# A change to a kernel

A Trainium2 kernel in Tile. Each change is traced through the code before it is run; then its result is given, and at the end why.

## The inputs

From the reference program:

~~~python
D_MODEL = 1024
BATCH = 1
SEQ = 512
DEPTH = 1
DEC_BATCH = 8
DEC_SEQ = 8
PAST_LEN = 256
PAGE_SIZE = 128
HEAD_DIM = 64
HEADS_PER_GROUP = 4
ATTN_GROUPS = ((128, 1), (512, 4), (2048, 16))
N_GROUPS = len(ATTN_GROUPS)
GROUP_WIDTH = HEADS_PER_GROUP * HEAD_DIM
WIN_STEPS = 128
BLOCK = WIN_STEPS
D_CONV = D_MODEL // 2
CONV_W = 3
D_FF = 4 * D_MODEL
ROPE_THETA = 10000.0
ALPHA = (2.0 * DEPTH) ** 0.25
BETA = (8.0 * DEPTH) ** -0.25
LN_EPS = 1e-5
ATTN_SCALE = HEAD_DIM ** -0.5
N_IN = 3 * D_CONV + 3 * N_GROUPS * GROUP_WIDTH + 2 * D_MODEL
kernel_name = 'hybrid_shortconv_dilated_swa_decoder_step'
_drawn_inputs = setup_inputs
def setup_inputs(seed: int = 0) -> dict:
    key = jax.random.key(seed)
    ks = jax.random.split(key, 20)
    f32 = jnp.float32
    def nrm(k, shape, scale):
        return jax.random.normal(k, shape, f32) * scale
    def kv_cache(k, window):
        return nrm(k, (DEPTH, DEC_BATCH, min(window, PAST_LEN), 2, HEADS_PER_GROUP, HEAD_DIM), 1.0)
    col_scale = jnp.concatenate(
        [jnp.ones((2 * D_CONV,), f32), jnp.full((D_CONV,), BETA, f32)]
        + [jnp.concatenate([jnp.ones((2 * GROUP_WIDTH,), f32), jnp.full((GROUP_WIDTH,), BETA, f32)]) for _ in range(N_GROUPS)]
        + [jnp.ones((2 * D_MODEL,), f32)])
    return {
        'x_prompt': nrm(ks[0], (BATCH, SEQ, D_MODEL), 1.0),
        'x_sample': nrm(ks[1], (DEC_BATCH, DEC_SEQ, D_MODEL), 1.0),
        'state_conv': nrm(ks[2], (DEPTH, DEC_BATCH, CONV_W - 1, D_CONV), 1.0),
        'cache_kv_w128': kv_cache(ks[3], ATTN_GROUPS[0][0]),
        'cache_kv_w512': kv_cache(ks[4], ATTN_GROUPS[1][0]),
        'cache_kv_w2048': kv_cache(ks[5], ATTN_GROUPS[2][0]),
        'w_in': nrm(ks[6], (DEPTH, D_MODEL, N_IN), D_MODEL ** -0.5) * col_scale,
        'b_gate': nrm(ks[7], (DEPTH, 2 * D_MODEL), 0.02),
        'conv_w': nrm(ks[8], (DEPTH, CONV_W, D_CONV), CONV_W ** -0.5),
        'w_conv_out': nrm(ks[9], (DEPTH, D_CONV, D_MODEL), BETA * D_CONV ** -0.5),
        'w_attn_out': nrm(ks[10], (DEPTH, GROUP_WIDTH, D_MODEL), BETA * GROUP_WIDTH ** -0.5),
        'w_o': nrm(ks[11], (DEPTH, D_MODEL, D_MODEL), BETA * D_MODEL ** -0.5),
        'ln1_g': 1.0 + nrm(ks[12], (DEPTH, D_MODEL), 0.02),
        'ln1_b': nrm(ks[13], (DEPTH, D_MODEL), 0.02),
        'w_up': nrm(ks[14], (DEPTH, D_MODEL, D_FF), BETA * D_MODEL ** -0.5),
        'w_down': nrm(ks[15], (DEPTH, D_FF, D_MODEL), BETA * D_FF ** -0.5),
        'ln2_g': 1.0 + nrm(ks[16], (DEPTH, D_MODEL), 0.02),
        'ln2_b': nrm(ks[17], (DEPTH, D_MODEL), 0.02),
    }
def setup_inputs(seed=0):
    import zlib
    import numpy as np
    out = dict(_drawn_inputs(seed))
    spreads = {}
    factors = {'b_gate': 59.266,
     'w_attn_out': 3.166,
     'ln1_g': 7.927,
     'ln1_b': 7.384,
     'ln2_g': 8.176,
     'ln2_b': 8.219}
    for name, (base, spread) in spreads.items():
        noise = np.random.default_rng([zlib.crc32(name.encode()), seed]).standard_normal(out[name].shape)
        drawn = base * np.exp(spread * noise) if base else spread * noise
        out[name] = __import__('jax').numpy.asarray(drawn.astype(out[name].dtype))
    for name, factor in factors.items():
        out[name] = (out[name] * factor).astype(out[name].dtype)
    return out
~~~

## The kernel

This version passes the check below. Parts that the changes do not touch are left out, as marked.

~~~python
from contextlib import ExitStack
import numpy as np
import concourse.bass as bass
import concourse.tile as tile
from concourse import mybir
F32 = mybir.dt.float32
F32R = mybir.dt.float32r
AF = mybir.ActivationFunctionType
ALU = mybir.AluOpType
AX = mybir.AxisListType
PSUM = bass.MemoryType.PSUM
D = 1024
# ... lines 13 to 24 stand in the diff
NEW_AT = {0: 128, 1: 192, 2: 640}
C_ID, C_BG, C_CW, C_E, C_BM, C_ST, C_END = 0, 128, 144, 156, 188, 444, 508
def _kt(w):
    k, n = w.shape
    return w.reshape(k // 128, 128, n).transpose(1, 0, 2).reshape(128, -1)
def _units(inp):
    w_in = inp["w_in"][0]
    units = []
    for g in QK_ORDER:
        off = 1536 + 768 * g
        for part in (0, 256):
            w = w_in[:, off + part:off + part + 256].reshape(D, 4, 2, 32)
            units.append(_kt(w[:, :, 0].reshape(D, 128)))
            units.append(_kt(w[:, :, 1].reshape(D, 128)))
    for g in QK_ORDER:
        w = _kt(w_in[:, 1536 + 768 * g + 512:1536 + 768 * g + 768])
        units += [w[:, :1024], w[:, 1024:]]
    for j in range(4):
        for part in (1024, 512, 0):
            units.append(_kt(w_in[:, part + 128 * j:part + 128 * j + 128]))
    for j in range(8):
        for part in (3840, 4864):
            units.append(_kt(w_in[:, part + 128 * j:part + 128 * j + 128]))
        c = slice(128 * j, 128 * j + 128)
        units.append(np.concatenate([_kt(inp["w_conv_out"][0][:, c]), _kt(inp["w_attn_out"][0][:, c]),
                                     np.zeros((128, 256), np.float32)], 1))
    w_o = inp["w_o"][0]
    for c in range(2):
        for k in range(4):
            units.append(_kt(w_o[256 * k:256 * k + 256, 512 * c:512 * c + 512]))
    for q in range(4):
        for f in range(8 * q, 8 * q + 8):
            units.append(_kt(inp["w_up"][0][:, 128 * f:128 * f + 128]))
        for j in range(8):
            units.append(_kt(inp["w_down"][0][1024 * q:1024 * q + 1024, 128 * j:128 * j + 128]))
    return np.stack(units)
def _constants():
# ... lines 62 to 79 left out
    for nh in range(2):
# ... lines 81 to 89 left out
    ident = np.eye(128)
# ... lines 91 to 93 left out
def _lay_out(inp):
    rope, masks, ident, e, bm = _constants()
# ... lines 96 to 103 left out
    consts[:, C_ST:C_ST + 64] = inp["state_conv"][0].reshape(8, 2, 4, 128).transpose(3, 2, 0, 1).reshape(128, 64)
    gb = np.concatenate([inp[n][0] for n in ("ln1_g", "ln1_b", "ln2_g", "ln2_b")])
    c0, c1, c2 = (inp[n][0] for n in ("cache_kv_w128", "cache_kv_w512", "cache_kv_w2048"))
    c2 = c2.reshape(8, 16, 2, 8, 2, 4, 64)
    c2a = c2[:, :, 0].reshape(8, 128, 2, 4, 64)
    def keys(c, per):
        n, kk = c.shape[:2]
        k = c[:, :, 0].reshape(n // per, per, kk, 2, 128)
        return k.transpose(0, 4, 1, 3, 2).reshape(n // per, 128, -1)
# ... lines 113 to 122 stand in the diff
        "gb": np.broadcast_to(gb[None], (128, 4096)),
        "kc": kc,
        "vc": vc.reshape(8, 128, 1024),
        "c2b": c2[:, :, 1].reshape(128, 4096),
    }
_OUTS = {"y": (NT, D), "k_new": (3, 128, 2, NT), "v_new": (3, 128, 4, 256), "v_smp": (3, 64, 256), "ust": (128, 72),
         "kc_out": (8, 128, 1024), "vc_out": (8, 128, 1024), "c2b_out": (128, 4096)}
def _gather(o):
    y = o["y"]
    y_prompt = y[:512].reshape(4, 128, D).transpose(1, 0, 2).reshape(1, 512, D)
    y_sample = y[512:].reshape(8, 8, D)
# ... lines 134 to 154 left out
    kc, vc = o["kc_out"], o["vc_out"].reshape(8, 128, 4, 4, 64)
# ... lines 156 to 159 left out
    old = [np.stack([k0, v0], 2), np.stack([k1, v1], 2),
           np.concatenate([c2a, c2b], 2).reshape(8, 256, 2, 4, 64)]
    prompt, sample = [], []
    for g, (keep_p, drop) in enumerate(((128, 8), (512, 0), (512, 0))):
        kp, ks = new_keys(g)
        vp, vs = new_values(g)
        prompt.append(np.ascontiguousarray(np.stack([kp, vp], 1)[-keep_p:][None, None]))
        sample.append(np.ascontiguousarray(np.concatenate([old[g][:, drop:], np.stack([ks, vs], 2)], 1)[None]))
    return (np.ascontiguousarray(y_prompt), np.ascontiguousarray(y_sample), np.ascontiguousarray(conv_prompt),
            *prompt, np.ascontiguousarray(conv_sample), *sample)
class Stream:
# ... lines 171 to 177 stand in the diff
        while self.loaded <= min(u, N_UNITS - 1):
# ... lines 179 to 185 stand in the diff
        nc = self.nc
        while self.done <= min(u, N_UNITS - 1):
            v = self.done
# ... lines 189 to 202 stand in the diff
        self.now, self.jobs = 0.0, []
    def add(self, gen, delay=0.0):
        self.jobs.append([self.now + delay, gen])
    def tick(self, cost):
        self.now += cost
        for job in self.jobs:
            ready = job[0]
            if ready() if callable(ready) else ready <= self.now:
                self.step(job)
                return
# ... lines 213 to 224 left out
def decoder_step(tc, a):
    nc = tc.nc
    with ExitStack() as ctx:
        ctx.enter_context(tc.manual_schedule())
        _decoder_step(ctx, tc, nc, a)
def _decoder_step(ctx, tc, nc, a):
    V, S, G, T, Q = nc.vector, nc.scalar, nc.gpsimd, nc.tensor, nc.sync
    side = Side()
    def pool(name, where="left"):
        st = ExitStack()
        return st, st.enter_context(tc.tile_pool(name=name, bufs=1, side=where))
    cpool = ctx.enter_context(tc.tile_pool(name="consts", bufs=1, side="left"))
    staging = ctx.enter_context(tc.tile_pool(name="staging", bufs=1, side="left"))
    stream = Stream(nc, staging, a["wall"])
    con = cpool.tile([128, C_END], F32, tag="con", name="con")
# ... lines 240 to 251 stand in the diff
    Vs01 = atpool.tile([128, 256], F32, tag="Vs01", name="Vs01")
    Vs2 = atpool.tile([64, 256], F32, tag="Vs2", name="Vs2")
    stat = atpool.tile([128, 16, 16], F32, tag="stat", name="stat")
    sstat = atpool.tile([128, 4, 2], F32, tag="sstat", name="sstat")
# ... lines 256 to 296 stand in the diff
        return z[:, :, :NB], [z[:, 0, :NB], z[:, 1, :NB]]
    def s_tile(name):
        return ps.tile([128, 512], F32, tag="s", name=name, bufs=2)
    def split_into(hi, lo, src):
        S.copy(hi, src)
        V.tensor_tensor(lo, src, hi.bitcast(F32), ALU.subtract)
    qk = {}
    P1 = P[:, 0:2048].rearrange("p (r h k) -> p r h k", r=4, h=4)
    P2 = P[:, 2048:4096].rearrange("p (r h k) -> p r h k", r=4, h=4)
    P0 = [P[:, 4096:4608].rearrange("p (h k) -> p h k", h=4)]
# ... lines 307 to 313 left out
    def scores_residue(g):
        q, k = qk[g]
        Pg, Mg = (P1, M1) if g == 1 else (P2, M2)
        mask = masks[:, 128 + 128 * g:256 + 128 * g]
        for r in range(0, 4, 2):
            banks = [s_tile(f"s{g}_{r}_{i}") for i in range(2)]
            for i in range(4):
                cols = slice(128 * (r + i // 2), 128 * (r + i // 2) + 128)
                for hh in range(2):
                    T.matmul(banks[hh][:, 128 * i:128 * i + 128], lhsT=seg(q, hh, i % 2, cols), rhs=seg(k, hh, i % 2, cols),
                             start=True, stop=True, skip_group_check=True)
            for hh in range(2):
                V.tensor_tensor(Pg[:, r:r + 2, hh::2].rearrange("p r h k -> p (r h) k"),
                                banks[hh].rearrange("p (i k) -> p i k", i=4),
                                mask.unsqueeze(1).broadcast_to((128, 4, 128)), ALU.add)
            V.tensor_reduce(Mg[:, r:r + 2], Pg[:, r:r + 2], AX.X, ALU.max)
            yield 3.0
        progress["scores"] += 1
    def scores_block():
        q, k = qk[0]
        for b in range(4):
            nk = 128 if b == 0 else 256
            mask = masks[:, 256 - nk:256].unsqueeze(1).broadcast_to((128, 2, nk))
            banks = [s_tile(f"s0_{b}_{i}") for i in range(2)]
            for pair in range(2):
                for hh in range(2):
                    T.matmul(banks[hh][:, nk * pair:nk * pair + nk], lhsT=seg(q, hh, pair, slice(128 * b, 128 * b + 128)),
                             rhs=seg(k, hh, pair, slice(128 * b + 128 - nk, 128 * b + 128)),
                             start=True, stop=True, skip_group_check=True)
            for hh in range(2):
                V.tensor_tensor(P0[b][:, hh::2], banks[hh][:, :2 * nk].rearrange("p (h k) -> p h k", h=2), mask, ALU.add)
            V.tensor_reduce(M0[:, b], P0[b], AX.X, ALU.max)
            yield 3.0
        progress["scores"] += 1
    kc_first = {1: 0, 2: 4, 0: 6}
    def scores_sample(g):
        q, k = qk[g]
        for h in range(4):
            G.tensor_copy(QB[64 * (h % 2):64 * (h % 2) + 64, h // 2, :, 8 * h:8 * h + 8],
# ... lines 353 to 358 stand in the diff
            s = s_tile(f"ss{g}_{nh}")
            for pair in range(2):
                for n4 in range(4):
                    n = 4 * nh + n4
                    i = kc_first[g] + n // per
                    kt = kc_tiles[i].rearrange("p (n a k) -> p n a k", n=per, a=2)
                    T.matmul(s[32 * n4:32 * n4 + 32, :nkeys], lhsT=QB[:, pair, n, :], rhs=kt[:, n % per, pair, :],
                             start=(pair == 0), stop=(pair == 1), skip_group_check=True)
            yield 0.5
            for pair in range(2):
                for n4 in range(4):
                    T.matmul(s[32 * n4:32 * n4 + 32, nkeys:nkeys + 64], lhsT=QB[:, pair, 4 * nh + n4, :],
                             rhs=k[:, pair, 512:576], start=(pair == 0), stop=(pair == 1), skip_group_check=True)
            V.tensor_tensor(Ps[:, nh, old:old + nkeys], s[:, :nkeys], masks[:, moff:moff + nkeys], ALU.add)
            mnew = masks[:, 1024 + 192 * nh + 64 * g:1024 + 192 * nh + 64 * g + 64]
# ... lines 374 to 382 stand in the diff
        for r in range(4):
            for b in range(4):
                V.tensor_copy(dst[32 * b:32 * b + 32, r, :], src[32 * r:32 * r + 32, b, :])
    flags = {}
    def softmax_sample():
        V.tensor_reduce(sstat[:, 0, :], Ps, AX.X, ALU.max)
        V.tensor_scalar(sstat[:, 1, :], sstat[:, 0, :], -0.125, None, op0=ALU.mult)
        for nh in range(2):
            S.activation(Ps[:, nh, :], Ps[:, nh, :], AF.Exp, bias=sstat[:, 1, nh:nh + 1], scale=0.125,
                         accum_out=sstat[:, 2, nh:nh + 1])
        yield 3.0
        V.reciprocal(sstat[:, 3, :], sstat[:, 2, :])
        for nh in range(2):
# ... lines 396 to 438 left out
    ya = []
    def values_prompt():
        for pair in range(2):
            ya.append(ps.tile([128, 512], F32, tag=f"ya{pair}", name=f"ya{pair}"))
        todo = [(g, r, r) for g in (1, 2) for r in range(4)] + [(0, b, c) for b in range(4) for c in range(max(b - 1, 0), b + 1)]
        held = []
        def products(item):
            n, g, at, c, pt = item
# ... lines 447 to 454 left out
        for n, (g, at, c) in enumerate(todo):
# ... lines 456 to 460 left out
            for h in range(4):
                if g:
                    src = (P1 if g == 1 else P2)[:, at, h, :]
                else:
                    first = 0 if at == 0 or c == at - 1 else 128
                    src = P0[at][:, h, first:first + 128]
# ... lines 467 to 469 left out
            held.append((n, g, at, c, pt))
            yield 0.0
            if len(held) > 1:
                products(held.pop(0))
                yield 0.0
        products(held.pop(0))
        for pair in range(2):
            split_into(yahl[:, 0, pair, :512], yahl[:, 1, pair, :512], ya[pair])
        yield 0.0
    vc_tiles = {}
    def load_vc(n):
# ... lines 481 to 492 stand in the diff
                T.transpose(s[:, 128 * c:128 * c + 128], chunks[c], ident)
            pt = cvpool.tile([128, 4, 128], F32, tag="pt", name=f"pstb{nh}", bufs=3)
            evac(0, pt, s.rearrange("p (h q) -> p h q", h=4))
            yield 0.5
            s2 = s_tile(f"psn{nh}")
            T.transpose(s2[:, 0:128], p[:, 128:256], ident)
            T.transpose(s2[:64, 128:256], p[:, 640:704], ident)
# ... lines 500 to 506 stand in the diff
            yield 0.0
            for c in range(4):
                for n4 in range(4):
                    n = 4 * nh + n4
                    T.matmul(o[32 * n4:32 * n4 + 32, :256], lhsT=pt[:, c, 32 * n4:32 * n4 + 32],
                             rhs=vc_tiles[n][:, 256 * c:256 * c + 256], start=False, stop=(c == 3), skip_group_check=True)
                if c == 1:
                    yield 0.0
# ... lines 515 to 521 stand in the diff
            z = s_tile(f"sy{nh}")
            for pair in range(2):
                T.matmul(z[:, 32 * pair:32 * pair + 32], lhsT=om[:, 128 * pair:128 * pair + 128], rhs=con[:, C_E:C_E + 32],
                         start=True, stop=True, skip_group_check=True)
            c = slice(512 + 32 * nh, 544 + 32 * nh)
            split_into(yahl[:, 0, :, c], yahl[:, 1, :, c], z[:, :64].rearrange("p (a b) -> p a b", a=2))
            yield 0.5
    flat = lambda ap: ap.rearrange("p b n -> p (b n)")
    def blocked(dst, p, q, op):
        dst, p, q = flat(dst), flat(p), flat(q)
        V.tensor_tensor(dst[:, :512].rearrange("p (b r i) -> p r b i", b=4, r=4),
                        p[:, :512].rearrange("p (r b i) -> p r b i", r=4, b=4),
# ... lines 534 to 555 stand in the diff
                G.tensor_tensor(t[0], t[0], t[2], ALU.subtract)
                G.tensor_tensor(t[1], t[1], t[3], ALU.add)
                rotated = t[0:2]
            else:
                blocked(t[3], t[0], t[2], ALU.subtract)
                V.tensor_tensor(t[0], zB, rope[:, 0], ALU.mult)
                blocked(t[2], t[1], t[0], ALU.add)
                rotated = (t[3], t[2])
            for h in range(4):
# ... lines 565 to 583 stand in the diff
                def stat_of(s):
                    return xhl[:, s, k, 128 * t:128 * t + rows]
                for n, (xs, ws) in enumerate(PASSES):
                    T.matmul(out, lhsT=stat_of(xs), rhs=wk[:, ws, kk:kk + 256],
                             start=(k == 0 and n == 0), stop=(k == 7 and n == 2), skip_group_check=True)
                side.tick(0.34)
# ... lines 590 to 600 stand in the diff
                S.copy(Vs2, out)
        Q.dma_start(a["v_new"][g], Vp[:, g])
# ... lines 603 to 610 stand in the diff
        load_vc(n)
    G.dma_start(a["c2b_out"], a["c2b"])
# ... lines 613 to 619 stand in the diff
        hh = cvpool.tile([128, 2, NB], F32, tag="hh", name=f"hh{j}")
        S.copy(hh, z)
        z, zs = z_tile(f"zc{j}")
        f_tile(stream.get(u + 1), xhl, 8, zs)
        uu = cvpool.tile([128, 2, NB], F32, tag="uu", name=f"uu{j}")
        V.tensor_tensor(uu, z, hh, ALU.mult)
        uf = flat(uu)
        us = uf[:, 512:576].rearrange("p (n t) -> p n t", n=8)
        G.tensor_copy(ust[:, j, 0:2], uf[:, 256:512].rearrange("p (r i) -> p r i", r=2)[:, :, 127])
        G.tensor_copy(ust[:, j, 2:18].rearrange("p (n t) -> p n t", n=8), us[:, :, 6:8])
        yt = cvpool.tile([128, NT], F32, tag="yt", name=f"yt{j}")
        w0, w1, w2 = (con[:, C_CW + 3 * j + i:C_CW + 3 * j + i + 1] for i in range(3))
        V.tensor_scalar(yt, uf, w2, None, op0=ALU.mult)
# ... lines 633 to 653 left out
    side.drain()
# ... lines 655 to 659 left out
    for j in range(8):
        sg = []
        for i in range(2):
# ... lines 663 to 668 left out
            sg.append(t)
        w = stream.get(u)
        u += 1
        m = []
        for i, (x, nk, w0) in enumerate(((ychl, 4, 0), (yahl, 2, 512))):
            z, zs = z_tile(f"zm{j}{i}")
            f_tile(w, x, nk, zs, w0)
            t = gtpool.tile([128, 2, NB], F32, tag=f"m{i}", name=f"m{j}{i}")
            V.tensor_tensor(t, z, sg[i], ALU.mult)
            m.append(t)
        mm = gtpool.tile([128, 2, NB], F32, tag="mm", name=f"mm{j}")
# ... lines 680 to 709 stand in the diff
            k = 2 * kk + i
            for m, (xs, ws) in enumerate(PASSES):
                T.matmul(out, lhsT=mxhl[:, xs, k, 128 * t:128 * t + n], rhs=w[:, ws, 512 * i:512 * i + 512],
                         start=(k == 0 and m == 0), stop=(k == 7 and m == 2), skip_group_check=True)
    def o_add(out, t, c):
# ... lines 715 to 727 stand in the diff
            s = t_tile(f"x1t{t}{h}")
            s4 = s.rearrange("p (j q) -> p j q", j=4)[:, :, :n]
            for j in range(4):
                c = 128 * (4 * h + j)
                T.transpose(s4[:, j, :], R[:n, t, c:c + 128], ident[:n, :n])
            d = slice(128 * t, 128 * t + n)
            split_into(x1hl[:, 0, 4 * h:4 * h + 4, d], x1hl[:, 1, 4 * h:4 * h + 4, d], s4)
    outs = [b_tile(f"o0{t}")[:rows[t], :] for t in range(5)]
    for kk in range(4):
        w = stream.get(u)
# ... lines 738 to 834 stand in the diff
    arrays = {f"in_{n}": np.ascontiguousarray(v) for n, v in _lay_out({n: np.asarray(v) for n, v in inputs.items()}).items()}
    nc = bacc.Bacc("TRN2", target_bir_lowering=False, num_devices=1)
    aps = {n[3:]: nc.dram_tensor(n, v.shape, F32, kind="ExternalInput").ap() for n, v in arrays.items()}
    for n, shape in _OUTS.items():
        aps[n] = nc.dram_tensor(f"out_{n}", shape, F32, kind="ExternalOutput").ap()
# ... lines 840 to 842 left out
    return _gather({n: np.asarray(r[f"out_{n}"]) for n in _OUTS})
~~~

## The check

Each version is built for the chip and then run in the instruction-level simulator with its race detector on. The run must end, and the outputs must be finite and agree with the reference within bounds. A version can fail by a data race, a semaphore race, a deadlock, NaN or inf, wrong values, a read of memory that it has not written, or a refusal by the build. The simulator fills memory that was never written with NaN and refuses most reads of bytes that still belong to an earlier tile. Tile gives a tile its slot at its first write; tiles of one tag take their slots in the order in which the code first writes them, while other ready work may be reordered; a deadlock over slots is found when the kernel is built.

## Change 1, to the kernel above

~~~diff
--- before.py
+++ after.py
@@ -13,12 +13,13 @@
 NT = 576
 NB = 288
 NEG = -1.0e30
+CUT = 704
 ALPHA = 2.0 ** 0.25
 EPS = 1e-5
+FB = (slice(0, 256), slice(256, NT))
 QK_ORDER = (1, 2, 0)
 N_UNITS = 126
-SPLIT_AHEAD = 3
-LOAD_AHEAD = 7
+FIRST_O = 54
 COST_K = 0.74
 GKEYS = {0: 128, 1: 256, 2: 128}
 OLD_AT = {0: 0, 1: 256, 2: 512}
@@ -113,10 +114,13 @@
     kc = np.concatenate([keys(c1, 2), keys(c2a, 4), keys(c0, 4)])
     vc = np.stack([c0[:, :, 1].reshape(8, 128, 256), c1[:, :128, 1].reshape(8, 128, 256),
                    c1[:, 128:, 1].reshape(8, 128, 256), c2a[:, :, 1].reshape(8, 128, 256)], 2)
+    units = _units(inp)
+    start = np.concatenate([x.T.reshape(8, 128, NT).transpose(1, 0, 2),
+                            *(units[i].reshape(128, 8, 128) for i in range(2))], 2)
     return {
-        "xT": x.T.reshape(8, 128, NT).transpose(1, 0, 2),
+        "start": start,
         "xr": x,
-        "wall": _units(inp),
+        "wall": units[2:],
         "rope": rope,
         "masks": masks,
         "consts": consts,
@@ -171,7 +175,8 @@
     def __init__(self, nc, pool, wall):
         self.nc, self.pool, self.wall = nc, pool, wall
         self.raw, self.hl = {}, {}
-        self.loaded = self.done = 0
+        self.loaded = self.done = 2
+        self.more = None
     def width(self, u):
         return 768 if 30 <= u < 54 and (u - 30) % 3 == 2 else 1024
     def load_to(self, u):
@@ -179,7 +184,7 @@
             v = self.loaded
             t = self.pool.tile([128, 1024], F32, tag="raw", name=f"raw{v}", bufs=4)
             w = self.width(v)
-            self.nc.sync.dma_start(t[:, :w], self.wall[v][:, :w])
+            self.nc.sync.dma_start(t[:, :w], self.wall[v - 2][:, :w])
             self.raw[v] = t
             self.loaded += 1
     def split_to(self, u):
@@ -189,14 +194,22 @@
             self.load_to(v)
             w = self.width(v)
             raw = self.raw.pop(v)
-            hl = self.pool.tile([128, 2, 1024], F32R, tag="hl", name=f"hl{v}", bufs=5)
+            hl = self.tile(v)
             nc.scalar.copy(hl[:, 0, :w], raw[:, :w])
             nc.vector.tensor_tensor(hl[:, 1, :w], raw[:, :w], hl[:, 0, :w].bitcast(F32), ALU.subtract)
             self.hl[v] = hl
             self.done += 1
+    def tile(self, v):
+        if v >= FIRST_O and (v - FIRST_O) % 8 >= 5:
+            return self.more.tile([128, 2, 1024], F32R, tag="hx", name=f"hl{v}", bufs=3)
+        return self.pool.tile([128, 2, 1024], F32R, tag="hl", name=f"hl{v}", bufs=5)
+    def prepare(self, u, ahead=None):
+        if ahead is None:
+            ahead = 3 if u < FIRST_O else 6
+        self.split_to(u + ahead)
+        self.load_to(u + ahead + 3)
     def get(self, u, ahead=None):
-        self.split_to(u + (SPLIT_AHEAD if ahead is None else ahead))
-        self.load_to(u + LOAD_AHEAD)
+        self.prepare(u, ahead)
         return self.hl.pop(u)
 class Side:
     def __init__(self):
@@ -240,12 +253,11 @@
     ident = con[:, C_ID:C_ID + 128]
     half = cpool.tile([128, 8], F32, tag="half", name="half")
     x_stack, xpool = pool("xpool")
-    at_stack, atpool = pool("attn")
+    at_stack, atpool = pool("attn", "right")
     qk_stack, qkpool = pool("qk")
     ps_stack = ExitStack()
     ps = ps_stack.enter_context(tc.tile_pool(name="ps", bufs=1, space=PSUM))
     xhl = xpool.tile([128, 2, 8, NT], F32R, tag="xhl", name="xhl")
-    yahl = xpool.tile([128, 2, 2, NT], F32R, tag="yahl", name="yahl")
     P = atpool.tile([128, 7680], F32, tag="P", name="P")
     Ps = atpool.tile([128, 2, 704], F32, tag="Ps", name="Ps")
     Vp = atpool.tile([128, 3, 4, 256], F32, tag="Vp", name="Vp")
@@ -256,41 +268,44 @@
     rope = qkpool.tile([128, 2, 2, NB], F32, tag="rope", name="rope")
     masks = qkpool.tile([128, 1408], F32, tag="masks", name="masks")
     QB = qkpool.tile([128, 2, 8, 32], F32, tag="QB", name="QB")
-    xraw = P[:, :8 * NT].rearrange("p (k n) -> p k n", k=8)
-    stream.load_to(0)
-    for blk in range(2):
-        for k4 in range(2):
-            ks, cs = slice(4 * k4, 4 * k4 + 4), slice(NB * blk, NB * blk + NB)
-            Q.dma_start(xraw[:, ks, cs], a["xT"][:, ks, cs])
-        if blk == 0:
-            stream.load_to(1)
+    raw = P[:, :8 * 832].rearrange("p (k n) -> p k n", k=8)
+    first = [stream.tile(0), stream.tile(1)]
+    for k in range(8):
+        Q.dma_start(raw[:, k, :], a["start"][:, k, :])
     stream.load_to(2)
     Q.dma_start(rope, a["rope"].rearrange("p c (b n) -> p c b n", b=2))
+    stream.load_to(5)
     Q.dma_start(con, a["consts"])
     Q.dma_start(masks, a["masks"])
     G.memset(QB, 0.0)
     G.memset(half, -0.5)
-    stream.split_to(0)
-    for blk in range(2):
-        for k4 in range(2):
-            ks, cs = slice(4 * k4, 4 * k4 + 4), slice(NB * blk, NB * blk + NB)
-            S.copy(xhl[:, 0, ks, cs], xraw[:, ks, cs])
-            V.tensor_tensor(xhl[:, 1, ks, cs], xraw[:, ks, cs], xhl[:, 0, ks, cs].bitcast(F32), ALU.subtract)
+    for k in range(8):
+        parts = [(xhl[:, 0, k, :], xhl[:, 1, k, :], raw[:, k, :NT])]
+        for i in range(2):
+            c = slice(128 * k, 128 * k + 128)
+            parts.append((first[i][:, 0, c], first[i][:, 1, c], raw[:, k, NT + 128 * i:NT + 128 * i + 128]))
+        for hi, _, src in parts:
+            S.copy(hi, src)
+        for hi, lo, src in parts:
+            V.tensor_tensor(lo, src, hi.bitcast(F32), ALU.subtract)
+    stream.split_to(2)
     kc_tiles = {}
     def load_kc(i):
-        t = qkpool.tile([128, 1024], F32, tag="kc", name=f"kc{i}", bufs=3)
+        t = qkpool.tile([128, 1024], F32, tag="kc", name=f"kc{i}", bufs=6)
         Q.dma_start(t, a["kc"][i])
         kc_tiles[i] = t
     def store_kc(i):
         Q.dma_start(a["kc_out"][i], kc_tiles[i])
     PASSES = ((0, 0), (0, 1), (1, 0))
+    def f_step(w, x, nk, z, w0, k):
+        for n, (ws, xs) in enumerate(PASSES):
+            for blk in range(2):
+                T.matmul(z[blk], lhsT=w[:, ws, w0 + 128 * k:w0 + 128 * k + 128],
+                         rhs=x[:, xs, k, NB * blk:NB * blk + NB],
+                         start=(k == 0 and n == 0), stop=(k == nk - 1 and n == 2), skip_group_check=True)
     def f_tile(w, x, nk, z, w0=0):
         for k in range(nk):
-            for n, (ws, xs) in enumerate(PASSES):
-                for blk in range(2):
-                    T.matmul(z[blk], lhsT=w[:, ws, w0 + 128 * k:w0 + 128 * k + 128],
-                             rhs=x[:, xs, k, NB * blk:NB * blk + NB],
-                             start=(k == 0 and n == 0), stop=(k == nk - 1 and n == 2), skip_group_check=True)
+            f_step(w, x, nk, z, w0, k)
             side.tick(COST_K)
     def z_tile(name):
         z = ps.tile([128, 2, 512], F32, tag="z", name=name, bufs=2)
@@ -353,6 +368,8 @@
                           q[64 * (h % 2):64 * (h % 2) + 64, h // 2, 512:576].rearrange("p (n t) -> p n t", n=8))
         yield 1.0
         nkeys, old, new = GKEYS[g], OLD_AT[g], NEW_AT[g]
+        for i in range(kc_first[g], kc_first[g] + (4 if g == 1 else 2)):
+            store_kc(i)
         moff = 512 + (0, 128, 384)[g]
         per = 2 if g == 1 else 4
         for nh in range(2):
@@ -374,9 +391,8 @@
             V.tensor_tensor(Ps[:, nh, new:new + 64], s[:, nkeys:nkeys + 64], mnew, ALU.add)
             lo = kc_first[g] + 4 * nh // per
             for i in range(lo, lo + 4 // per):
-                store_kc(i)
-                if i + 3 < 8:
-                    load_kc(i + 3)
+                if i + 6 < 8:
+                    load_kc(i + 6)
             yield 1.5
         progress["scores"] += 1
     def swap(dst, src):
@@ -481,12 +497,19 @@
         t = cvpool.tile([128, 1024], F32, tag="vc", name=f"vc{n}", bufs=4)
         Q.dma_start(t, a["vc"][n])
         vc_tiles[n] = t
+    def store_vc(nh):
+        for n in range(4 * nh, 4 * nh + 4):
+            Q.dma_start(a["vc_out"][n], vc_tiles[n])
     def values_sample():
+        store_vc(0)
         while "ps" not in flags:
             yield lambda: "ps" in flags
         yield 3.0
         for nh in range(2):
             p = Ps[:, nh, :]
+            if nh == 1:
+                yield 10.0
+                store_vc(1)
             chunks = [p[:, 0:128], p[:, 256:384], p[:, 384:512], p[:, 512:640]]
             s = s_tile(f"pst{nh}")
             for c in range(4):
@@ -500,7 +523,7 @@
             pn = cvpool.tile([128, 4, 128], F32, tag="pt", name=f"pnb{nh}", bufs=3)
             V.tensor_copy(pn[:, 0, :], s2[:, 0:128])
             V.tensor_copy(pn[:64, 1, :], s2[:64, 128:256])
-            yield 1.0
+            yield 3.0
             o = s_tile(f"so{nh}")
             T.matmul(o[:, :256], lhsT=pn[:, 0, :], rhs=Vs01, start=True, stop=False, skip_group_check=True)
             T.matmul(o[:, :256], lhsT=pn[:64, 1, :], rhs=Vs2, start=False, stop=False, skip_group_check=True)
@@ -515,7 +538,6 @@
             om = cvpool.tile([128, 256], F32, tag="om", name=f"om{nh}")
             V.tensor_tensor(om, o[:, :256], con[:, C_BM:C_BM + 256], ALU.mult)
             for n in range(4 * nh, 4 * nh + 4):
-                Q.dma_start(a["vc_out"][n], vc_tiles[n])
                 if nh == 0:
                     load_vc(n + 4)
             yield 1.0
@@ -534,22 +556,28 @@
                         q[:, :512].rearrange("p (r b i) -> p r b i", r=4, b=4), op)
         V.tensor_tensor(dst[:, 512:], p[:, 512:], q[:, 512:], op)
     u = 0
-    for i in range(3):
-        load_kc(i)
     for gi, g in enumerate(QK_ORDER):
         tiles = []
         for part in range(2):
             dst = qkpool.tile([128, 2, NT], F32, tag="qk"[part], name=f"{'qk'[part]}{g}", bufs=2)
             tiles.append(dst)
             zA, zAs = z_tile(f"zA{g}{part}")
-            f_tile(stream.get(u), xhl, 8, zAs)
+            if u == 0:
+                zB, zBs = z_tile("zB_first")
+                for k in range(8):
+                    for w, z in ((first[0], zAs), (first[1], zBs)):
+                        f_step(w, xhl, 8, z, 0, k)
+            else:
+                f_tile(stream.get(u), xhl, 8, zAs)
             u += 1
             t = [qkpool.tile([128, 2, NB], F32, tag=f"rt{i}", name=f"rt{g}{part}{i}") for i in range(4)]
             V.tensor_tensor(t[0], zA, rope[:, 0], ALU.mult)
             V.tensor_tensor(t[1], zA, rope[:, 1], ALU.mult)
-            zB, zBs = z_tile(f"zB{g}{part}")
-            f_tile(stream.get(u), xhl, 8, zBs)
+            if u > 1:
+                zB, zBs = z_tile(f"zB{g}{part}")
+                f_tile(stream.get(u), xhl, 8, zBs)
             u += 1
+            stream.prepare(u)
             V.tensor_tensor(t[2], zB, rope[:, 1], ALU.mult)
             if g:
                 V.tensor_tensor(t[3], zB, rope[:, 0], ALU.mult)
@@ -565,19 +593,19 @@
                 for i in range(2):
                     lo = 64 * (h % 2) + 32 * i
                     Q.dma_start(dst[lo:lo + 32, h // 2, :], flat(rotated[i][32 * h:32 * h + 32]))
+            for i in {(1, 0): (0, 1), (1, 1): (2, 3), (2, 0): (4, 5)}.get((g, part), ()):
+                load_kc(i)
         Q.dma_start(a["k_new"][g], tiles[1])
         qk[g] = tiles
-        side.add(scores_residue(g) if g else scores_block(), 8.0)
-        side.add(scores_sample(g), 8.0)
+        side.add(scores_residue(g) if g else scores_block(), 14.0)
+        side.add(scores_sample(g), 14.0)
     for g in QK_ORDER:
         w = [stream.get(u), stream.get(u + 1, 2)]
         u += 2
-        z = None
         for t in range(5):
-            if t % 2 == 0:
-                z = ps.tile([128, 2, 512], F32, tag="z", name=f"v{g}{t}", bufs=2)
             rows = 128 if t < 4 else 64
-            out = z[:rows, t % 2, :256]
+            bank = ps.tile([128, 512], F32, tag=f"ya{(t + g) % 2}", name=f"v{g}{t}")
+            out = bank[:rows, :256]
             for k in range(8):
                 wk = w[k // 4]
                 kk = 256 * (k % 4)
@@ -590,11 +618,8 @@
             if t < 4 and g:
                 S.copy(Vp[:, g, t, :], out)
             elif t < 4:
-                if t % 2 == 0:
-                    vr = qkpool.tile([128, 2, NB], F32, tag=f"rt{t // 2}", name=f"vr{t}")
-                S.copy(vr[:, t % 2, :256], out)
                 for b in range(4):
-                    Q.dma_start(Vp[32 * t:32 * t + 32, 0, b, :], vr[32 * b:32 * b + 32, t % 2, :256])
+                    S.copy(Vp[32 * t:32 * t + 32, 0, b, :], out[32 * b:32 * b + 32, :])
             elif g < 2:
                 S.copy(Vs01[64 * g:64 * g + 64, :], out)
             else:
@@ -603,8 +628,9 @@
         Q.dma_start(a["v_smp"][g], Vs01[64 * g:64 * g + 64, :] if g < 2 else Vs2)
     side.drain()
     qk_stack.close()
+    yc_stack, ycpool = pool("yc")
     cv_stack, cvpool = pool("cv")
-    yc_stack, ycpool = pool("yc", "right")
+    yahl = ycpool.tile([128, 2, 2, NT], F32R, tag="yahl", name="yahl")
     ychl = ycpool.tile([128, 2, 4, NT], F32R, tag="ychl", name="ychl")
     ust = cvpool.tile([128, 4, 18], F32, tag="ust", name="ust")
     for n in range(4):
@@ -613,7 +639,7 @@
     side.add(softmax_prompt())
     side.add(softmax_sample())
     side.add(values_prompt())
-    side.add(values_sample())
+    side.add(values_sample(), 8.0)
     for j in range(4):
         z, zs = z_tile(f"zh{j}")
         f_tile(stream.get(u), xhl, 8, zs)
@@ -680,30 +706,48 @@
         V.tensor_tensor(mm, m[0], m[1], ALU.add)
         split_into(mxhl[:, 0, j], mxhl[:, 1, j], flat(mm))
     gt_stack.close()
+    yc_stack.close()
     x_stack.close()
     ps_stack.close()
     ps2 = ctx.enter_context(tc.tile_pool(name="ps2", bufs=1, space=PSUM))
     rp = ctx.enter_context(tc.tile_pool(name="rp", bufs=1, side="left"))
     R = rp.tile([128, 5, D], F32, tag="R", name="R")
-    gb = rp.tile([128, 4, D], F32, tag="gb", name="gb")
+    gb = rp.tile([128, 2, D], F32, tag="gb", name="gb")
     x1hl = rp.tile([128, 2, 8, NT], F32R, tag="x1hl", name="x1hl")
-    lst = rp.tile([128, 5, 16], F32, tag="lst", name="lst")
+    lst = rp.tile([128, 5, 52], F32, tag="lst", name="lst")
+    G.memset(lst[:, 4, :], 1.0)
+    stream.more = ctx.enter_context(tc.tile_pool(name="hx", bufs=1, side="left"))
     Q.dma_start(R[:, 0:4, :], a["xr"][0:512].rearrange("(r p) d -> p r d", r=4))
     Q.dma_start(R[:64, 4, :], a["xr"][512:576])
-    Q.dma_start(gb, a["gb"].rearrange("p (a d) -> p a d", a=4))
+    Q.dma_start(gb, a["gb"][:, 0:2 * D].rearrange("p (a d) -> p a d", a=2))
     rows = (128, 128, 128, 128, 64)
     def b_tile(name):
         return ps2.tile([128, 512], F32, tag="b", name=name, bufs=6)
     def t_tile(name):
         return ps2.tile([128, 512], F32, tag="t", name=name, bufs=2)
-    def stats(t, c):
+    MEAN, VAR, RSTD, NMR = 48, 49, 50, 51
+    def at(t, c):
+        return lst[:rows[t], t, c:c + 1]
+    def stats(t, lo, hi, width):
         n = rows[t]
-        V.bn_stats(lst[:n, t, 6 * c:6 * c + 6], R[:n, t, 512 * c:512 * c + 512])
-    def moments(t):
+        for c in range(lo // width, hi // width):
+            V.bn_stats(lst[:n, t, 6 * c:6 * c + 6], R[:n, t, width * c:width * c + width])
+    def moments(t, chunks):
         n = rows[t]
-        V.bn_aggr(lst[:n, t, 12:14], lst[:n, t, 0:12].rearrange("p (c s) -> p c s", c=2))
-        V.tensor_scalar(lst[:n, t, 14:15], lst[:n, t, 13:14], EPS, None, op0=ALU.add)
-        G.tensor_tensor(lst[:n, t, 15:16], lst[:n, t, 14:15], half[:n, 0:1], ALU.pow)
+        V.bn_aggr(lst[:n, t, MEAN:MEAN + 2], lst[:n, t, 0:6 * chunks].rearrange("p (c s) -> p c s", c=chunks))
+        V.tensor_scalar(at(t, VAR), at(t, VAR), EPS, None, op0=ALU.add)
+        G.tensor_tensor(at(t, RSTD), at(t, VAR), half[:rows[t], 0:1], ALU.pow)
+    def shift(t):
+        V.scalar_tensor_tensor(at(t, NMR), at(t, MEAN), -1.0, at(t, RSTD), op0=ALU.mult, op1=ALU.mult)
+    def centre(t):
+        r = R[:rows[t], t, :]
+        S.activation(r, r, AF.Identity, bias=at(t, NMR), scale=at(t, RSTD))
+    def affine(t, lo=0, hi=D, cut=CUT):
+        n = rows[t]
+        cut = lo + (hi - lo) * cut // D
+        for i, op in enumerate((ALU.mult, ALU.add)):
+            for eng, c in ((V, slice(lo, cut)), (G, slice(cut, hi))):
+                eng.tensor_tensor(R[:n, t, c], R[:n, t, c], gb[:n, i, c], op)
     def o_products(out, t, w, kk, wo):
         n = rows[t]
         for i in range(2):
@@ -715,13 +759,7 @@
         n = rows[t]
         r = R[:n, t, 512 * c:512 * c + 512]
         V.scalar_tensor_tensor(r, r, ALPHA, out, op0=ALU.mult, op1=ALU.add)
-        stats(t, c)
-    def normalise(t):
-        n = rows[t]
-        r = R[:n, t, :]
-        V.tensor_scalar(r, r, lst[:n, t, 12:13], lst[:n, t, 15:16], op0=ALU.subtract, op1=ALU.mult)
-        V.tensor_tensor(r, r, gb[:n, 0, :], ALU.mult)
-        V.tensor_tensor(r, r, gb[:n, 1, :], ALU.add)
+        stats(t, 512 * c, 512 * c + 512, 512)
     def turn(t):
         n = rows[t]
         for h in range(2):
@@ -738,97 +776,127 @@
         u += 1
         for t in range(5):
             o_products(outs[t], t, w, kk, 0)
-    for t in range(5):
-        o_add(outs[t], t, 0)
-    ws = [stream.get(u + kk, 3 - kk) for kk in range(4)]
+            if kk == 3:
+                o_add(outs[t], t, 0)
+    ws = [stream.get(u + kk, 7 - kk) for kk in range(4)]
     u += 4
     for t in range(5):
         out = b_tile(f"o1{t}")[:rows[t], :]
         for kk in range(4):
             o_products(out, t, ws[kk], kk, 1)
         o_add(out, t, 1)
-        moments(t)
-        normalise(t)
+        moments(t, 2)
+        if t:
+            affine(t - 1)
+        shift(t)
         if t > 1:
             turn(t - 2)
+        centre(t)
+    affine(4)
+    Q.dma_start(gb, a["gb"][:, 2 * D:].rearrange("p (a d) -> p a d", a=2))
     mx_stack.close()
-    yc_stack.close()
     fp = ctx.enter_context(tc.tile_pool(name="fp", bufs=1, side="left"))
     hid = fp.tile([128, 2, 8, NT], F32R, tag="hid", name="hid")
-    yT = fp.tile([128, 8, 2, NB], F32, tag="yT", name="yT")
-    def block(w, x, nk, z, blk):
-        for k in range(nk):
+    yT = fp.tile([128, 8, NT], F32, tag="yT", name="yT")
+    def block(w, x, z, blk):
+        for k in range(8):
             for n, (ws, xs) in enumerate(PASSES):
-                T.matmul(z, lhsT=w[:, ws, 128 * k:128 * k + 128], rhs=x[:, xs, k, NB * blk:NB * blk + NB],
-                         start=(k == 0 and n == 0), stop=(k == nk - 1 and n == 2), skip_group_check=True)
-            side.tick(COST_K / 2)
+                T.matmul(z, lhsT=w[:, ws, 128 * k:128 * k + 128], rhs=x[:, xs, k, FB[blk]],
+                         start=(k == 0 and n == 0), stop=(k == 7 and n == 2), skip_group_check=True)
     def up_post(f, blk, z):
-        c = slice(NB * blk, NB * blk + NB)
-        h1 = fp.tile([128, NB], F32, tag="h1", name=f"h1_{f}{blk}", bufs=2)
-        h2 = fp.tile([128, NB], F32, tag="h2", name=f"h2_{f}{blk}", bufs=2)
+        c = FB[blk]
+        w = c.stop - c.start
+        h1 = fp.tile([128, 320], F32, tag="h1", name=f"h1_{f}{blk}", bufs=2)[:, :w]
+        h2 = fp.tile([128, 320], F32, tag="h2", name=f"h2_{f}{blk}", bufs=2)[:, :w]
         S.activation(h1, z, AF.Relu)
         V.tensor_tensor(h2, h1, h1, ALU.mult)
         split_into(hid[:, 0, f, c], hid[:, 1, f, c], h2)
-    def both(w, x, nk, z):
-        for k in range(nk):
+    def both(w, x, z):
+        for k in range(8):
             for n, (ws, xs) in enumerate(PASSES):
                 for blk in range(2):
-                    T.matmul(z[blk], lhsT=w[:, ws, 128 * k:128 * k + 128], rhs=x[:, xs, k, NB * blk:NB * blk + NB],
-                             start=(k == 0 and n == 0), stop=(k == nk - 1 and n == 2), skip_group_check=True)
-            side.tick(COST_K)
-    def y_add(t, j0):
+                    T.matmul(z[blk], lhsT=w[:, ws, 128 * k:128 * k + 128], rhs=x[:, xs, k, FB[blk]],
+                             start=(k == 0 and n == 0), stop=(k == 7 and n == 2), skip_group_check=True)
+    def bank(name, blk):
+        return b_tile(name)[:, :FB[blk].stop - FB[blk].start]
+    def y_add(t, j0, j1):
         n = rows[t]
         s = t_tile(f"y{t}{j0}")
-        for j in range(j0, j0 + 4):
-            T.transpose(s[:n, 128 * (j - j0):128 * (j - j0) + 128], yT[:, j].rearrange("p b n -> p (b n)")[:, 128 * t:128 * t + n], ident)
-        c = j0 // 4
-        r = R[:n, t, 512 * c:512 * c + 512]
-        V.scalar_tensor_tensor(r, r, ALPHA, s[:n, :], op0=ALU.mult, op1=ALU.add)
-        stats(t, c)
+        for j in range(j0, j1):
+            T.transpose(s[:n, 128 * (j - j0):128 * (j - j0) + 128], yT[:, j, 128 * t:128 * t + n], ident)
+        r = R[:n, t, 128 * j0:128 * j1]
+        V.scalar_tensor_tensor(r, r, ALPHA, s[:n, :128 * (j1 - j0)], op0=ALU.mult, op1=ALU.add)
+        stats(t, 128 * j0, 128 * j1, 128)
+    def finish(tiles):
+        lo, hi = tiles[0], tiles[-1] + 1
+        def of_all(c):
+            return lst[:, lo:hi, c]
+        def start():
+            for t in tiles:
+                V.bn_aggr(lst[:, t, MEAN:MEAN + 2], lst[:, t, 0:48].rearrange("p (c s) -> p c s", c=8))
+            V.tensor_scalar(of_all(VAR), of_all(VAR), EPS, None, op0=ALU.add)
+            G.tensor_tensor(of_all(RSTD), of_all(VAR), half[:, 0:len(tiles)], ALU.pow)
+        def scale():
+            V.scalar_tensor_tensor(of_all(NMR), of_all(MEAN), -1.0, of_all(RSTD), op0=ALU.mult, op1=ALU.mult)
+        def part(t, h):
+            c = slice(512 * h, 512 * h + 512)
+            r = R[:, t, c]
+            S.activation(r, r, AF.Identity, bias=at(t, NMR), scale=at(t, RSTD))
+            V.tensor_tensor(r, r, gb[:, 0, c], ALU.mult)
+            (G if t == tiles[0] else V).tensor_tensor(r, r, gb[:, 1, c], ALU.add)
+            Q.dma_start(a["y"][128 * t:128 * t + rows[t], c], R[:rows[t], t, c])
+        parts = [lambda t=t, h=h: part(t, h) for h in range(2) for t in tiles]
+        return [start, scale] + parts
     for q in range(4):
         if q == 0:
-            turn(3)
-            ws = [stream.get(u + f, 3 - f) for f in range(4)]
+            ws = []
             for f in range(4):
-                z = b_tile(f"u0{f}")[:, :NB]
-                block(ws[f], x1hl, 8, z, 0)
+                ws.append(stream.get(u + f, 3))
+                z = bank(f"u0{f}", 0)
+                block(ws[f], x1hl, z, 0)
+                if f < 3:
+                    turn(f + 2)
                 up_post(f, 0, z)
-                if f == 1:
-                    turn(4)
             for f in range(4):
-                z = b_tile(f"u1{f}")[:, :NB]
-                block(ws[f], x1hl, 8, z, 1)
+                z = bank(f"u1{f}", 1)
+                block(ws[f], x1hl, z, 1)
                 up_post(f, 1, z)
-            todo = range(4, 8)
             u += 4
-        else:
-            todo = range(8)
-        for f in todo:
-            z = [b_tile(f"u{q}{f}{blk}")[:, :NB] for blk in range(2)]
-            both(stream.get(u), x1hl, 8, z)
+        for f in range(0 if q else 4, 8):
+            z = [bank(f"u{q}{f}{blk}", blk) for blk in range(2)]
+            both(stream.get(u), x1hl, z)
             u += 1
             for blk in range(2):
                 up_post(f, blk, z[blk])
+        if q < 3:
+            for j in range(8):
+                z = [bank(f"d{q}{j}{blk}", blk) for blk in range(2)]
+                both(stream.get(u), hid, z)
+                u += 1
+                for blk in range(2):
+                    if q == 0:
+                        S.copy(yT[:, j, FB[blk]], z[blk])
+                    else:
+                        V.tensor_tensor(yT[:, j, FB[blk]], yT[:, j, FB[blk]], z[blk], ALU.add)
+    ws = {}
+    adds, ends = [], []
+    for blk, tiles in ((1, (2, 3, 4)), (0, (0, 1))):
         for j in range(8):
-            z = [b_tile(f"d{q}{j}{blk}")[:, :NB] for blk in range(2)]
-            both(stream.get(u), hid, 8, z)
-            u += 1
-            for blk in range(2):
-                if q == 0:
-                    S.copy(yT[:, j, blk], z[blk])
-                else:
-                    V.tensor_tensor(yT[:, j, blk], yT[:, j, blk], z[blk], ALU.add)
-            if q == 3 and j in (4, 5):
-                for t in ((0, 1, 2) if j == 4 else (3, 4)):
-                    y_add(t, 0)
-    for t in range(5):
-        y_add(t, 4)
-        moments(t)
-        n = rows[t]
-        r = R[:n, t, :]
-        V.scalar_tensor_tensor(r, r, lst[:n, t, 12:13], gb[:n, 2, :], op0=ALU.subtract, op1=ALU.mult)
-        V.scalar_tensor_tensor(r, r, lst[:n, t, 15:16], gb[:n, 3, :], op0=ALU.mult, op1=ALU.add)
-        Q.dma_start(a["y"][128 * t:128 * t + n], r)
+            if blk:
+                ws[j] = stream.get(u)
+                u += 1
+            z = bank(f"d3{j}{blk}", blk)
+            block(ws[j], hid, z, blk)
+            for work in adds + ends[:2]:
+                work()
+            adds = []
+            del ends[:2]
+            V.tensor_tensor(yT[:, j, FB[blk]], yT[:, j, FB[blk]], z, ALU.add)
+            if j in (1, 3, 5, 6, 7):
+                adds = [lambda t=t, j0=(0, 0, 0, 2, 0, 4, 6, 7)[j], j1=j + 1: y_add(t, j0, j1) for t in tiles]
+        ends = finish(tiles)
+    for work in adds + ends:
+        work()
 def kernel(**inputs):
     import concourse.bacc as bacc
     from concourse.bass_utils import run_bass_kernel_spmd
~~~

### Trace

1. Hunks in order.
 - Constants: CUT, FB = columns 0:256 and 256:576, FIRST_O = 54.
 - Layout: "start" is [128, 8, 832] and "wall" drops units 0 and 1.
 - Stream: `done` and `loaded` start at 2, reads `wall[v - 2]`, new tag "hx" (3 slots) beside "hl" (5), and `prepare`.
 - Pools: attn goes to the right side and yahl leaves xpool.
 - Start: `raw` is a view of P, with one DMA per k.
 - kc: 3 to 6 slots, stores moved earlier.
 - `f_step`; vc stores moved; a longer yield before `so`.
 - QK loop: the first pair is interleaved. V loop: banks "ya0"/"ya1" and direct copies into Vp.
 - yc moves to the left side.
 - rp: gb is halved, lst is [128, 5, 52], plus a memset of lst[:, 4].
 - Layer norm split into stats/moments/shift/centre/affine.
 - FFN uses FB. The last down projection is done in halves with `finish`.

2. Does the start layout agree? x gives 576 columns, and two units give 128 each, so 832 per k and 6656 of P's 7680 columns. The split reads `raw[:, k, :NT]` and `NT + 128 * i`. It writes columns 128k of `first[i]`, which is where `f_step` reads lhsT. `wall[v - 2]` for v = 2..125 is 0..123, the 124 units left. The indices agree.

3. Does the QK phase fit SBUF? Bytes per partition:
 - consts 2032 + 32;
 - staging 16384 + 40960;
 - xhl 36864;
 - attn 30720 + 5632 + 12288 + 1024 + 1024 + 1024 + 32 = 51744;
 - qk: rope 4608, masks 5632, QB 2048, kc 24576, q/k 18432, rt 9216 = 64512.

 The total is 212528, and padding con to 32 bytes makes 212544. The Trainium skill's SBUF page gives about 208 KiB usable, which is 212992. It fits by a few hundred bytes. PSUM holds z 4 banks, s 2, ya 2, which is 8.

4. Do the hl slots lock? After units 0, 1, 2, `prepare(2)` splits 3, 4, 5, and unit 5 takes slot 0, whose reads are already issued. In the o phase the units with (v − 54) % 8 in 5..7 use hx. At u = 57 the split reaches 63; units 62 and 63 reuse the slots of 54 and 55. The held set 58..61 comes with a split to 65: hl has 58, 62, 63, 64, 65 and hx has 59, 60, 61. In steady state u + 6 needs the slot of u − 2, already consumed. In the last projection units 118..125 are all held, five hl and three hx. Before `more` is set, the largest split is 53 + 3 = 56, below 59. No cycle is met.

5. Can a kc slot be overwritten early? For g = 1 all four stores are issued before any reload; `load_kc(i + 6)` gives 6 and 7 after the nh = 0 matmuls on 0 and 1. Groups 2 and 0 read 4, 5 and 6, 7. The reuse is tracked per tile, so the store precedes it.

6. vc: `store_vc(0)` is issued after the loads of 0..3, and the slots are reloaded only in the nh = 0 pass; `store_vc(1)` comes after loads 4..7. Tag "pt" has three slots, and the longer yield keeps two of them longer beside `values_prompt`. The lines that say when that job pauses are left out, so no finding rests there.

7. V loop: each bank has 128 rows by 256 columns in use, one chain with start at k = 0, n = 0. `S.copy(Vp[32 * t..., 0, b, :], out[32 * b...])` starts on multiples of 32 at both ends. The mapping is the one the removed DMAs had.

8. Is the order of the first layer norm right? At t: moments(t), affine(t−1), shift(t), turn(t−2), centre(t). So turn(0) at t = 2 follows affine(0) at t = 1. At t = 4, turn(2) runs, and f = 0 runs turn(2) again; R is unchanged between, so the same values are rewritten. turn(3) and turn(4) follow affine(4). Block 0 reads columns 0:256, tiles 0 and 1, already turned. gb's second half is loaded after affine(4), its last reader. All these functions slice R by `rows[t]`.

9. Does the FFN phase fit? R 20480, gb 8192, x1hl 36864, lst 1056, hx 24576, hid 36864, yT 18432, h1/h2 5120, consts 2080, staging 57344 give 211008. It fits under about 212,800 by about 1,800 bytes.

10. `y_add` ranges: j = 1, 3, 5, 6, 7 give 0:2, 2:4, 4:6, 6:7, 7:8, so eight 128-column statistics fill lst 0:48. Work set at j runs after the next block, after the yT write of j. At blk 0, j = 0, the adds of 6..7 come before `start`, then `scale`. The order is right.

11. `finish((2, 3, 4))` uses all partitions: `V.bn_aggr(lst[:, t, MEAN:MEAN + 2], lst[:, t, 0:48]...)`. For t = 4 the rows 64..127 of lst are read. Who writes them? `G.memset(lst[:, 4, :], 1.0)` does, and the later writes before this read cover only rows 0..63. That read is covered.

12. `part(4, 0)`: `r = R[:, t, c]` is 128 rows by 512 columns, and `S.activation(r, r, AF.Identity, bias=at(t, NMR), scale=at(t, RSTD))` reads all of it. Who writes R[64:128, 4, :]? The writers of `R[:, 4, :]` before this read are:
 - `Q.dma_start(R[:64, 4, :], ...)`: rows 0..63;
 - o_add: `R[:n, t, ...]`, n = 64;
 - centre: `R[:rows[t], t, :]`;
 - affine: `R[:n, ...]`;
 - y_add: `R[:n, ...]`.

 R is first allocated in rp, whose code is printed whole, and no memset touches it. So rows 64..127 of tile 4 have no writer before this read. Those bytes lie where xhl and the other closed left-side pools were, so they hold an earlier tile's data or were never written. Limiting the output DMA to `R[:rows[t], t, c]` does not help: the read itself comes first.

13. The same instruction pairs a 128-row input with `at(4, ...)`, a 64-row bias and scale. The Trainium skill describes the operand as [128, 1] per partition but does not say whether a shorter one is refused. A build refusal is therefore possible, but no printed line states one.

14. Weighing: steps 2 to 11 close or stay undecided only on left-out lines. Step 12 holds on every schedule, since no instruction writes those rows before this read. The forecast is a refused read of R[64:128, 4, 0:512] by the activation in `part`, late in the run; a build refusal over the 64-row scalars ranks second.

Verdict before the run: it reads memory that it has not written, or goes out of bounds (chance of passing: 6 in 100).

### Result

The version was refused by the build.

~~~text
AssertionError: activation bias partition size mismatch: AP[0] has 64 partitions, AP[1] has 128 partitions
  line 242, in decoder_step: _decoder_step(ctx, tc, nc, a)
  line 891, in _decoder_step: work()
  line 848, in <lambda>: parts = [lambda t=t, h=h: part(t, h) for h in range(2) for t in tiles]
  line 844, in part: S.activation(r, r, AF.Identity, bias=at(t, NMR), scale=at(t, RSTD))
~~~

## Trying a fix

Steps 12 and 13 found it: the 64 partitions are `bias=at(4, NMR)`, the 128 are `r = R[:, t, c]` in `part`, here for t = 4. The input, and both `gb` operands with it, must stop at `rows[t]`; widening `at` would leave step 12's unwritten read.

~~~diff
--- before.py
+++ after.py
@@ -841,8 +841,9 @@
         def part(t, h):
             c = slice(512 * h, 512 * h + 512)
-            r = R[:, t, c]
+            n = rows[t]
+            r = R[:n, t, c]
             S.activation(r, r, AF.Identity, bias=at(t, NMR), scale=at(t, RSTD))
-            V.tensor_tensor(r, r, gb[:, 0, c], ALU.mult)
-            (G if t == tiles[0] else V).tensor_tensor(r, r, gb[:, 1, c], ALU.add)
+            V.tensor_tensor(r, r, gb[:n, 0, c], ALU.mult)
+            (G if t == tiles[0] else V).tensor_tensor(r, r, gb[:n, 1, c], ALU.add)
             Q.dma_start(a["y"][128 * t:128 * t + rows[t], c], R[:rows[t], t, c])
         parts = [lambda t=t, h=h: part(t, h) for h in range(2) for t in tiles]
~~~

For t = 4 every operand of `part` now covers 64 partitions, all written; the other tiles keep 128. The statistics in `start` and `scale` still read 128 rows of `lst`, which the memset covers. No tile or byte is added. The build stopped before slots, space and races were all judged, so the thin SBUF margins of steps 3 and 9, or an ordering in left-out lines, could still fail. Chance of passing: 73 in 100.

The patched version passed the check.

The run confirms the cut to `rows[t]` as the cure, though it was not run on a chip. Both mends ran together, so the cut of `gb` is not proven alone. Shorter operands add no ordering. Nothing of the change is given up: `finish` still works on tiles 2, 3 and 4 together, with its statistics over 128 rows. The memset covers those rows of `lst` for tile 4 alone; for tiles 0 to 3 `stats` writes all 128. The spaces and orderings that the forecast feared raised no failure.

## Why change 1 failed

The deciding rule comes from the message: an activation's bias must span as many partitions as its data. Before the change the last layer norm had no activation, and it cut everything to one count: `r = R[:n, t, :]` went with `lst[:n, t, 12:13]` and `gb[:n, 2, :]`.

On a chip. The build refuses this version, so no program exists and nothing reaches a chip.

The trace in hindsight. Step 13 found the very pair, a "128-row input with `at(4, ...)`, a 64-row bias and scale". The false step is the forecast of step 14, which ranked the refusal second after step 13 had noted that "no printed line states" one. Operand shapes are checked while the instruction is built; the unwritten rows of step 12 could matter only in a run. By order alone, a possible refusal had to be weighed before a run-time read. `centre` gave the contrast in print: its `r = R[:rows[t], t, :]` matches `at(t, ...)`.

Step 12's fault, the unwritten rows 64 to 127 of `R[:, 4, :]`, is real by the printed writers, but no run reached it; the patched version lacks it, since `part` reads `R[:n, t, c]`.

Step 7's "128 rows" is a slip for t = 4, where `out` takes 64 rows of its bank; nothing it finds turns on that. Step 10's "the adds of 6..7" at blk 0, j = 0 is a slip: the adds 6:7 already run at blk 1, j = 7, and 7:8 alone remain, which leaves the order it finds unchanged.

To carry over. When code is rewritten to work on whole tiles, compare the partition count of each activation's data with that of its per-partition bias and scale, above all for a short last tile. A bias whose count differs from the data's stops the build before any unwritten row can be read.
